# A change to a kernel

A Trainium2 kernel in Tile for eight cores. Each change is traced through the code before it is run; then its result is given, and at the end why.

## The inputs

From the reference program:

~~~python
D_MODEL = 1024
BATCH = 1
SEQ = 1024
DEPTH = 1
DEC_BATCH = 1
DEC_SEQ = 256
PAST_LEN = 128
F32 = jnp.float32
N_MIXERS = 4
EXPAND = 2
E_WIDTH = EXPAND * D_MODEL
NORM_EPS = 1e-6
CHUNK = 64
HG_DK = 128
HG_HEADS = E_WIDTH // HG_DK
HG_DV = E_WIDTH // HG_HEADS
HY_EMB = 33
HY_BANDS = (HY_EMB - 1) // 2
HY_FH = 64
HY_INNER = 2
HY_SHORT = 3
HY_FAST_DECAY = 0.3
HY_SLOW_DECAY = 1.5
HY_TARGET = 1e-2
HY_FILTER_SCALE = 0.05
RT_HEADS = 4
RT_QK = D_MODEL
RT_DK = RT_QK // RT_HEADS
RT_DV = E_WIDTH // RT_HEADS
RT_ROPE_BASE = 10000.0
LRU_CONV = 4
LRU_BLOCKS = 16
LRU_BS = E_WIDTH // LRU_BLOCKS
LRU_C = 8.0
N_HG = len(range(0, DEPTH, N_MIXERS))
N_HY = len(range(1, DEPTH, N_MIXERS))
N_RT = len(range(2, DEPTH, N_MIXERS))
N_LRU = len(range(3, DEPTH, N_MIXERS))
kernel_name = 'hybrid_bidir_interleaved_encoder'
~~~

The reference program's inputs, by name, type and shape, before any split over the cores:

~~~text
x_prompt: bfloat16 [1, 1024, 1024]
x_sample: bfloat16 [1, 256, 1024]
c_prompt: bfloat16 [1, 1024]
c_sample: bfloat16 [1, 1024]
ada_w: bfloat16 [1, 1024, 3072]
ada_b: bfloat16 [1, 3072]
norm_g: bfloat16 [1, 1024]
final_g: bfloat16 [1024]
hg_lb: bfloat16 [2, 2048]
hg_w_in: bfloat16 [1, 1024, 10240]
hg_norm_g: bfloat16 [1, 128]
hg_w_out: bfloat16 [1, 2048, 1024]
hy_w_in: bfloat16 [0, 1024, 8192]
hy_b_in: bfloat16 [0, 8192]
hy_conv_w: bfloat16 [0, 3, 6144]
hy_conv_b: bfloat16 [0, 6144]
hy_f_w1: bfloat16 [0, 33, 64]
hy_f_b1: bfloat16 [0, 64]
hy_f_w2: bfloat16 [0, 2, 64, 64]
hy_f_b2: bfloat16 [0, 2, 64]
hy_f_wout: bfloat16 [0, 64, 4096]
hy_f_freq: bfloat16 [0, 64]
hy_skip: bfloat16 [0, 2048]
hy_w_out: bfloat16 [0, 2048, 1024]
rt_w_in: bfloat16 [0, 1024, 6144]
rt_gn_g: bfloat16 [0, 2048]
rt_w_out: bfloat16 [0, 2048, 1024]
lru_w_in: bfloat16 [0, 1024, 4096]
lru_conv_w: bfloat16 [0, 4, 2048]
lru_conv_b: bfloat16 [0, 2048]
lru_gate_w: bfloat16 [0, 2, 2, 16, 128, 128]
lru_gate_b: bfloat16 [0, 2, 2, 2048]
lru_lambda: bfloat16 [0, 2, 2048]
lru_w_out: bfloat16 [0, 2048, 1024]
~~~

## The kernel

This version passes the check below.

~~~python
from contextlib import ExitStack
import numpy as np
import ml_dtypes
import concourse.bass as bass
import concourse.tile as tile
from concourse import mybir
from concourse.libnrt import TRN2_NUM_CORES_PER_NODE, ArmIdentity, PhysicalAddress, get_dma_mask_from_physical
from concourse.kernels.custom_comms.mesh import tile_mesh_allgather_device, tile_mesh_alltoall_device
F32 = mybir.dt.float32
BF16 = mybir.dt.bfloat16
U16 = mybir.dt.uint16
ACT = mybir.ActivationFunctionType
ALU = mybir.AluOpType
ALL8 = ("core_a", "core_b", "hbm")
GROUPS = [list(range(8))]
D = 1024
NTOK = 1280
NBLK = 10
NCH = 20
KT = 8
QSCALE = 2.0 ** -6
ONESV = 2.0 ** 12 / 128.0
EPS = 1e-6
TGS = [(0, 256), (256, 256), (512, 512), (1024, 256)]
WGS = [(0, 512, (0, 1)), (512, 512, (2,)), (1024, 256, (3,))]
TG_OF = [0, 0, 1, 1, 2, 2, 2, 2, 3, 3]
SQ_ENG = "avavavavav"
SET_E = "natural_log_exp_and_others"
SET_S = "sigmoid_and_others"
def input_shard_spec():
    return {
        "ada_w": (None, None, ALL8),
        "ada_b": (None, ALL8),
        "hg_lb": (None, ALL8),
    }
def weave(main, side, start=0, every=1):
    side = list(side)
    for i, m in enumerate(main):
        m()
        if i >= start:
            for _ in range(every):
                if side:
                    side.pop(0)()
    for s in side:
        s()
def kernel(tc: tile.TileContext, ins: dict, outs: list) -> None:
    nc = tc.nc
    xp, xs = ins["x_prompt"], ins["x_sample"]
    w_in, w_out = ins["hg_w_in"], ins["hg_w_out"]
    ident_np = np.eye(128, dtype=ml_dtypes.bfloat16)
    s_i, t_i = np.meshgrid(np.arange(128), np.arange(128), indexing="ij")
    m_f = (s_i <= t_i).astype(np.uint16)
    m_b = (s_i >= t_i).astype(np.uint16)
    mask_np = np.stack([m_f, m_b], axis=1)
    sel_np = ((s_i % 32) == (t_i % 32)).astype(np.float32)
    ident_d = nc.inline_tensor(ident_np, name="ident_c")
    mask_d = nc.inline_tensor(np.ascontiguousarray(mask_np), name="mask_c")
    sel_d = nc.inline_tensor(sel_np, name="sel_c")
    pid = nc.sync.partition_id()
    with ExitStack() as es:
        pool = lambda name, bufs, **kw: es.enter_context(tc.tile_pool(name=name, bufs=bufs, **kw))
        cst = pool("cst", 1)
        wk = pool("wk", 2)
        wp = pool("wp", 1)
        psA = pool("psA", 3, space=bass.MemoryType.PSUM)
        psS = pool("psS", 2, space=bass.MemoryType.PSUM)
        psU = pool("psU", 2, space=bass.MemoryType.PSUM)
        psO = pool("psO", 1, space=bass.MemoryType.PSUM)
        es.enter_context(tc.manual_schedule(engines={mybir.EngineType.PE, mybir.EngineType.Activation, mybir.EngineType.DVE}))
        nc.scalar.preload_act_table_set(SET_E)
        sgp = pool("sgp", 1)
        early_es = ExitStack()
        ep = early_es.enter_context(tc.tile_pool(name="early", bufs=1))
        cT = cst.tile([128, 2, 8], BF16, name="cT")
        nc.sync.dma_start(out=cT[:, 0, :], in_=ins["c_prompt"][0, :].rearrange("(p k) -> p k", p=128))
        nc.sync.dma_start(out=cT[:, 1, :], in_=ins["c_sample"][0, :].rearrange("(p k) -> p k", p=128))
        adaw = ep.tile([128, 8, 384], BF16, name="adaw")
        nc.sync.dma_start(out=adaw[:], in_=ins["ada_w"][0].rearrange("(p k) c -> p k c", p=128))
        ident = cst.tile([128, 128], BF16, name="ident")
        nc.sync.dma_start(out=ident[:], in_=ident_d[:, :])
        vecs = cst.tile([128, 128], BF16, name="vecs")
        nc.vector.memset(vecs[:], 0.0)
        nc.sync.dma_start(out=vecs[0:8, :], in_=ins["norm_g"][0].rearrange("(k p) -> k p", p=128))
        nc.sync.dma_start(out=vecs[8:11, :], in_=ins["ada_b"][0].rearrange("(k p) -> k p", p=128))
        nc.sync.dma_start(out=vecs[11:15, :], in_=ins["hg_lb"][:, :].rearrange("l (k p) -> (l k) p", p=128))
        nc.sync.dma_start(out=vecs[15:16, :], in_=ins["hg_norm_g"][:, :])
        xt = [ep.tile([128, D], BF16, name=f"x{b}") for b in range(NBLK)]
        wseg = {}
        def load_x(b0, b1):
            for b in range(b0, b1):
                src = xp[0, b * 128:(b + 1) * 128, :] if b < 8 else xs[0, (b - 8) * 128:(b - 7) * 128, :]
                nc.sync.dma_start(out=xt[b][:], in_=src)
        def load_w(sname, seg):
            w = wp.tile([128, 8, 256], BF16, name=f"w_{sname}", tag=f"w_{sname}")
            nc.sync.dma_start(
                out=w[:],
                in_=w_in[0][:, bass.ds(pid * 256 + seg * 2048, 256)].rearrange("(k p) c -> p k c", p=128),
            )
            wseg[sname] = w
        load_x(0, 2)
        load_w("ff", 1)
        load_x(2, 4)
        load_w("fb", 2)
        load_x(4, 10)
        load_w("q", 0)
        load_w("z", 4)
        load_w("v", 3)
        mask = cst.tile([128, 2, 128], U16, name="mask")
        nc.sync.dma_start(out=mask[:], in_=mask_d[:, :, :])
        sel = cst.tile([128, 128], F32, name="sel")
        nc.sync.dma_start(out=sel[:], in_=sel_d[:, :])
        wo_v = w_out[0].rearrange("(r h p) c -> p h r c", h=2, p=128)
        wo0 = cst.tile([128, 8, D], BF16, name="wo0")
        for i in range(2):
            nc.sync.dma_start(out=wo0[:, 4 * i:4 * i + 4, :], in_=wo_v[:, 0, 4 * i:4 * i + 4, :])
        epst = cst.tile([128, 1], F32, name="epst")
        nc.vector.memset(epst[:], EPS)
        ce = cst.tile([128, 16], F32, name="ce")
        nc.scalar.activation(ce[:], cT[:].rearrange("p a b -> p (a b)"), ACT.Exp, scale=-1.0)
        nc.vector.tensor_scalar(ce[:], ce[:], 1.0, None, ALU.add)
        nc.vector.reciprocal(ce[:], ce[:])
        cs = cst.tile([128, 2, 8], BF16, name="cs")
        nc.vector.tensor_tensor(cs[:].rearrange("p a b -> p (a b)"), ce[:], cT[:].rearrange("p a b -> p (a b)"), ALU.mult)
        aps = psS.tile([128, 8], F32, name="aps", tag="s")
        for j in range(3):
            for k in range(8):
                nc.tensor.matmul(aps[:, 2 * j:2 * j + 2], lhsT=adaw[:, k, 128 * j:128 * j + 128], rhs=cs[:, :, k],
                                 start=(k == 0), stop=(k == 7))
        vps = psS.tile([128, 128], BF16, name="vps", tag="s")
        nc.tensor.transpose(vps[:], vecs[:], ident[:])
        vv = cst.tile([128, 16], F32, name="vv")
        nc.vector.tensor_copy(vv[:], vps[:, 0:16])
        adam = cst.tile([128, 3, 2], F32, name="adam")
        nc.vector.tensor_tensor(adam[:], aps[:, 0:6].rearrange("p (a b) -> p a b", b=2),
                                vv[:, 8:11].unsqueeze(2).to_broadcast([128, 3, 2]), ALU.add)
        modr = cst.tile([128, 8, 6], F32, name="modr")
        tile_mesh_allgather_device(tc, modr[:], adam[:].rearrange("p a b -> p (a b)"), "R p f -> S p R f", replica_groups=GROUPS)
        mod = modr[:].rearrange("p r (j s) -> p (r j) s", s=2)
        amul = cst.tile([128, 8, 2], F32, name="amul")
        shf = cst.tile([128, 8, 2], F32, name="shf")
        def modulation():
            nc.vector.scalar_tensor_tensor(amul[:], mod[:, 8:16, :], 1.0, vv[:, 0:8].unsqueeze(2).to_broadcast([128, 8, 2]),
                                           ALU.add, ALU.mult)
            nc.vector.tensor_copy(shf[:], mod[:, 0:8, :])
        lbt = cst.tile([128, 4, 2], F32, name="lbt")
        lb = cst.tile([128, 2], F32, name="lb")
        oml = cst.tile([128, 2], F32, name="oml")
        noml = cst.tile([128, 2], F32, name="noml")
        ngs = cst.tile([128, 1], F32, name="ngs")
        mx, e0, e1, sm = (lbt[:, i, :] for i in range(4))
        def lower_bound_exp():
            l0, l1 = vv[:, 11:13], vv[:, 13:15]
            nc.vector.tensor_tensor(mx, l0, l1, ALU.max)
            nc.vector.tensor_tensor(e0, l0, mx, ALU.subtract)
            nc.vector.tensor_tensor(e1, l1, mx, ALU.subtract)
            nc.scalar.activation(lbt[:, 1:3, :], lbt[:, 1:3, :], ACT.Exp)
        def lower_bound():
            nc.vector.tensor_tensor(sm, e0, e1, ALU.add)
            nc.vector.reciprocal(sm, sm)
            nc.vector.tensor_tensor(lb[:], e0, sm, ALU.mult)
            nc.vector.tensor_tensor(oml[:], e1, sm, ALU.mult)
            nc.vector.tensor_scalar(noml[:], oml[:], -1.0, None, ALU.mult)
            nc.vector.tensor_scalar(ngs[:], vv[:, 15:16], 1.0 / QSCALE, None, ALU.mult)
        ps_rot = [(psA, "a"), (psS, "s"), (psU, "u"), (psO, "o")]
        rot = [0, 0, 0, 1, 1, 2, 2, 3]
        hT = [cst.tile([128, 8, n], BF16, name=f"hT{gi}", tag=f"hT{gi}") for gi, (t0, n) in enumerate(TGS)]
        dgs = {}
        ss = cst.tile([128, NBLK], F32, name="ss")
        def square(b):
            junk = ep.tile([128, D], BF16, name="junk", tag="junk", bufs=3)
            if SQ_ENG[b] == "a":
                nc.scalar.activation(junk[:], xt[b][:], ACT.Square, accum_out=ss[:, b:b + 1])
            else:
                eng = nc.vector if SQ_ENG[b] == "v" else nc.gpsimd
                eng.scalar_tensor_tensor(junk[:], xt[b][:], 1.0, xt[b][:], ALU.mult, ALU.mult, accum_out=ss[:, b:b + 1])
        mhalf = cst.tile([128, 8], F32, name="mhalf")
        nc.gpsimd.memset(mhalf[:], -0.5)
        def rstd(b0, b1, on_pool=False):
            r = ss[:, b0:b1]
            if on_pool:
                nc.gpsimd.tensor_scalar(r, r, 1.0 / D, EPS, ALU.mult, ALU.add)
                nc.gpsimd.tensor_tensor(r, r, mhalf[:, 0:b1 - b0], ALU.pow)
            else:
                nc.scalar.activation(r, r, ACT.Ln, scale=1.0 / D, bias=epst[:])
                nc.scalar.activation(r, r, ACT.Exp, scale=-0.5)
            for b in range(b0, b1):
                dg = ep.tile([128, 128], BF16, name="dg", tag="dg", bufs=10)
                nc.vector.tensor_scalar(dg[:], ident[:], ss[:, b:b + 1], None, ALU.mult)
                dgs[b] = dg
        xcnt = [0]
        def xT_group(gi, k, wide):
            t0, n = TGS[gi]
            nb = n // 128
            sq = 0 if gi < 3 else 1
            if wide:
                pp, tg = ps_rot[rot[xcnt[0] % 8]]
            else:
                pp, tg = ps_rot[(1, 1, 2, 2, 3)[xcnt[0] % 5]]
            ps = pp.tile([128, 512], F32, name="xps", tag=tg)
            xcnt[0] += 1
            for j in range(nb):
                nc.tensor.matmul(ps[:, 128 * j:128 * j + 128], lhsT=xt[t0 // 128 + j][:, 128 * k:128 * k + 128],
                                 rhs=dgs[t0 // 128 + j][:], start=True, stop=True)
            if k % 2 == 0:
                nc.scalar.activation(hT[gi][:, k, :], ps[:, 0:n], ACT.Identity, scale=amul[:, k, sq:sq + 1], bias=shf[:, k, sq:sq + 1])
            else:
                nc.vector.tensor_scalar(hT[gi][:, k, :], ps[:, 0:n], amul[:, k, sq:sq + 1], shf[:, k, sq:sq + 1], ALU.mult, ALU.add)
        square(0)
        square(1)
        rstd(0, 2)
        lower_bound_exp()
        modulation()
        for k in range(8):
            xT_group(0, k, True)
        square(2)
        square(3)
        rstd(2, 4)
        lower_bound()
        ones = cst.tile([128, 128], BF16, name="ones")
        nc.gpsimd.memset(ones[:], ONESV)
        rmask = cst.tile([128, 640], BF16, name="rmask")
        nc.gpsimd.memset(rmask[:], 1.0)
        nc.gpsimd.memset(rmask[:].rearrange("p (c j) -> p c j", j=32)[:, :, 0:1], 0.0)
        sgs = {(h, d): sgp.tile([128, NTOK], F32, name=f"sg{h}{d}", tag=f"sg{h}{d}") for h in range(2) for d in range(2)}
        def proj_mm(w, c0, gi):
            n = TGS[gi][1]
            ps = psA.tile([128, 512], F32, name="ps", tag="a")
            for k in range(8):
                nc.tensor.matmul(ps[:, 0:n], lhsT=w[:, k, c0:c0 + 128], rhs=hT[gi][:, k, :], start=(k == 0), stop=(k == 7))
            return ps[:, 0:n]
        def p_f(h, d, gi):
            t0, n = TGS[gi]
            ps = proj_mm(wseg["ff" if d == 0 else "fb"], 128 * h, gi)
            nc.scalar.activation(sgs[h, d][:, t0:t0 + n], ps, ACT.Sigmoid)
        def proj_wide(w, c0, wi):
            ps = psA.tile([128, 512], F32, name="ps", tag="a")
            for gi in WGS[wi][2]:
                o0, n = TGS[gi][0] - WGS[wi][0], TGS[gi][1]
                for k in range(8):
                    nc.tensor.matmul(ps[:, o0:o0 + n], lhsT=w[:, k, c0:c0 + 128], rhs=hT[gi][:, k, :], start=(k == 0), stop=(k == 7))
            return ps[:, 0:WGS[wi][1]]
        qs = {}
        def p_q(h, wi):
            t0, n, _ = WGS[wi]
            if h not in qs:
                qs[h] = hd.tile([128, NTOK], BF16, name=f"qs{h}")
            ps = proj_wide(wseg["q"], 128 * h, wi)
            nc.scalar.activation(qs[h][:, t0:t0 + n], ps, ACT.Copy, scale=QSCALE)
        def q_gate(h):
            sm_ = hd.tile([128, NTOK], BF16, name="sgm", tag="sgm", bufs=2)
            nc.scalar.activation(sm_[:], qs[h][:], ACT.Sigmoid, scale=1.0 / QSCALE)
            nc.gpsimd.tensor_tensor(qs[h][:], qs[h][:], sm_[:], ALU.mult)
        zr = {}
        def p_z(h, wi):
            t0, n, _ = WGS[wi]
            if h not in zr:
                zr[h] = sgp.tile([128, NTOK], BF16, name=f"zr{h}", tag=f"sg0{h}")
            ps = proj_wide(wseg["z"], 128 * h, wi)
            nc.scalar.activation(zr[h][:, t0:t0 + n], ps, ACT.Copy)
        def z_gate(h):
            sm_ = hd.tile([128, NTOK], BF16, name="sgm", tag="sgm", bufs=2)
            nc.scalar.activation(sm_[:], zr[h][:], ACT.Sigmoid)
            nc.gpsimd.tensor_tensor(zr[h][:], zr[h][:], sm_[:], ALU.mult)
        kks = {}
        def mk_kk(h, d, eng):
            kk = sgp.tile([128, NTOK], BF16, name=f"kk{h}{d}")
            if eng == "a":
                nc.scalar.activation(kk[:], sgs[h, d][:], ACT.Identity, scale=noml[:, h:h + 1], bias=oml[:, h:h + 1])
            else:
                nc.vector.tensor_scalar(kk[:], sgs[h, d][:], noml[:, h:h + 1], oml[:, h:h + 1], ALU.mult, ALU.add)
            kks[h, d] = kk
        gb = cst.tile([128, D], BF16, name="gb")
        gbs = cst.tile([128, 256], BF16, name="gbs")
        gate16 = cst.tile([128, 2, 8], BF16, name="gate16")
        gT = cst.tile([16, 128], BF16, name="gT")
        gdram = nc.dram_tensor("gate_rows", [2, 8, 128], BF16, kind="Internal")
        def gate_rows():
            nc.vector.tensor_copy(gate16[:], mod[:, 16:24, :].rearrange("p k s -> p s k"))
            gps = psS.tile([16, 128], BF16, name="gps", tag="s")
            nc.tensor.transpose(gps[:], gate16[:].rearrange("p s k -> p (s k)"), ident[:])
            nc.vector.tensor_copy(gT[:], gps[:])
            nc.sync.dma_start(out=gdram[:, :, :].rearrange("s k p -> (s k) p"), in_=gT[:])
            nc.sync.dma_start(out=gb[:], in_=gdram[0, :, :].rearrange("k p -> (k p)").partition_broadcast(128))
            for j in range(4):
                nc.sync.dma_start(out=gbs[32 * j:32 * j + 32, :],
                                  in_=gdram[1, 2 * j:2 * j + 2, :].rearrange("k p -> (k p)").partition_broadcast(32))
        nc.scalar.preload_act_table_set(SET_S)
        P = lambda fn, *a: (lambda: fn(*a))
        p_f(0, 0, 0)
        p_f(1, 0, 0)
        for k in range(8):
            xT_group(1, k, False)
        square(4)
        square(5)
        p_f(0, 1, 0)
        square(6)
        square(7)
        p_f(1, 1, 0)
        rstd(4, 8, True)
        square(8)
        square(9)
        rstd(8, 10, True)
        weave([P(p_f, 0, 0, 1), P(p_f, 1, 0, 1), P(p_f, 0, 1, 1), P(p_f, 1, 1, 1)],
              [P(xT_group, 2, k, False) for k in range(8)], 0, 3)
        weave([P(p_f, 0, 0, 2), P(p_f, 0, 1, 2)],
              [P(xT_group, 3, k, False) for k in range(8)], 0, 4)
        p_f(0, 0, 3)
        mk_kk(0, 0, "v")
        p_f(0, 1, 3)
        mk_kk(0, 1, "v")
        p_f(1, 0, 2)
        p_f(1, 0, 3)
        mk_kk(1, 0, "v")
        p_f(1, 1, 2)
        p_f(1, 1, 3)
        mk_kk(1, 1, "v")
        early_es.close()
        main_es = ExitStack()
        hd = main_es.enter_context(tc.tile_pool(name="hd", bufs=1, reuse_waits="tile"))
        vfull = hd.tile([128, NBLK, 256], BF16, name="vfull")
        Pb, kx, gX = [[], []], [], []
        for d in range(2):
            for h in range(2):
                p = hd.tile([128, NBLK, 128], BF16, name=f"P{h}{d}")
                nc.gpsimd.memset(p[:], 0.0)
                Pb[h].append(p)
            p = hd.tile([128, NTOK], BF16, name=f"kx{d}")
            nc.gpsimd.memset(p[:], 0.0)
            kx.append(p)
            p = hd.tile([128, NCH, 32], F32, name=f"gX{d}")
            nc.gpsimd.memset(p[:, :, 31:32] if d == 0 else p[:, :, 0:1], 0.0)
            gX.append(p)
        def p_v(b2):
            ps = psA.tile([128, 512], F32, name="ps", tag="a")
            for bb in range(2):
                b = 2 * b2 + bb
                gi = TG_OF[b]
                tl = b * 128 - TGS[gi][0]
                for k in range(8):
                    nc.tensor.matmul(ps[:, 256 * bb:256 * bb + 256], lhsT=hT[gi][:, k, tl:tl + 128], rhs=wseg["v"][:, k, :],
                                     start=(k == 0), stop=(k == 7))
            nc.scalar.activation(vfull[:, 2 * b2:2 * b2 + 2, :].rearrange("p b c -> p (b c)"), ps[:], ACT.Copy)
        fl = lambda ap: ap.rearrange("p c j -> p (c j)")
        nat = lambda t: t[:].rearrange("p (c h j) -> p h c j", h=2, j=32)
        c64 = lambda t: t[:].rearrange("p (c j) -> p c j", j=64)
        b2c = lambda t: t[:].rearrange("p (b c j) -> p b c j", c=2, j=64)
        bc64 = lambda ap: ap.unsqueeze(2).to_broadcast([128, NBLK, 64])
        def gating(h, d, res):
            sg3 = c64(sgs[h, d])
            sc, bi = oml[:, h:h + 1], lb[:, h:h + 1]
            gI = hd.tile([128, NCH, 32], F32, name="gI", tag="gI", bufs=2)
            gE = hd.tile([128, NCH], F32, name="gE", tag="gE", bufs=3)
            dd = hd.tile([128, 2, NCH, 32], F32, name="dd", tag="dd", bufs=2)
            f, l = d, 1 - d
            lr = hd.tile([128, 2, NCH], F32, name="lr", tag="lr", bufs=2)
            lq = hd.tile([128, 3, NBLK], F32, name="lq", tag="lq", bufs=2)
            x1 = hd.tile([128, NBLK, 2], BF16, name="x1", tag="x1", bufs=2)
            x2 = hd.tile([128, NBLK, 2], BF16, name="x2", tag="x2", bufs=2)
            x3 = hd.tile([128, 2, NBLK], BF16, name="x3", tag="x3", bufs=2)
            ww = hd.tile([128, NBLK], F32, name="ww", tag=f"ww{d}", bufs=2)
            two = lambda ap: ap.rearrange("p (b c) -> p b c", c=2)
            ctx = {}
            def s1():
                if d == 0:
                    nc.scalar.activation(gI[:], sg3[:, :, 32:64], ACT.Ln, scale=sc, bias=bi)
                    nc.vector.tensor_tensor_scan(fl(dd[:, 1]), rmask[:], fl(gI[:]), 0.0, ALU.mult, ALU.add)
                else:
                    nc.scalar.activation(gI[:], sg3[:, :, 0:32], ACT.Ln, scale=sc, bias=bi)
                    nc.vector.tensor_tensor_scan(fl(dd[:, 0])[:, ::-1], rmask[:], fl(gI[:])[:, ::-1], 0.0, ALU.mult, ALU.add)
            def s2():
                if d == 0:
                    nc.scalar.activation(gX[0][:, :, 0:31], sg3[:, :, 1:32], ACT.Ln, scale=sc, bias=bi)
                    nc.scalar.activation(gE[:], sg3[:, :, 0], ACT.Ln, scale=sc, bias=bi)
                    nc.vector.tensor_tensor_scan(fl(dd[:, 0])[:, ::-1], rmask[:], fl(gX[0][:])[:, ::-1], 0.0, ALU.mult, ALU.subtract)
                    e1_, e2_ = dd[:, 1, :, 31], dd[:, 0, :, 0]
                else:
                    nc.scalar.activation(gX[1][:, :, 1:32], sg3[:, :, 32:63], ACT.Ln, scale=sc, bias=bi)
                    nc.scalar.activation(gE[:], sg3[:, :, 63], ACT.Ln, scale=sc, bias=bi)
                    nc.vector.tensor_tensor_scan(fl(dd[:, 1]), rmask[:], fl(gX[1][:]), 0.0, ALU.mult, ALU.subtract)
                    e1_, e2_ = dd[:, 0, :, 0], dd[:, 1, :, 31]
                nc.vector.tensor_tensor(lr[:, 0, :], gE[:], e2_, ALU.subtract)
                nc.vector.tensor_tensor(lr[:, 1, :], e1_, lr[:, 0, :], ALU.add)
                e1b, r2b, wb = two(e1_), two(lr[:, 0, :]), two(lr[:, 1, :])
                nc.vector.tensor_tensor(lq[:, 0, :], e1b[:, :, f], wb[:, :, l], ALU.add)
                nc.vector.tensor_tensor(lq[:, 1, :], r2b[:, :, l], wb[:, :, f], ALU.add)
                nc.vector.tensor_tensor(lq[:, 2, :], wb[:, :, f], wb[:, :, l], ALU.add)
                ctx["e1"] = e1b
                ddf = dd[:].rearrange("p h c j -> p (h c j)")
                nc.vector.tensor_scalar(ddf, ddf, -86.0, 86.0, ALU.max, ALU.min)
            def s3():
                ei = hd.tile([128, NTOK], BF16, name="ei", tag="ei")
                nc.scalar.activation(nat(ei), dd[:], ACT.Exp, scale=-1.0)
                nc.scalar.activation(x1[:], ctx["e1"], ACT.Exp)
                nc.scalar.activation(x3[:], lq[:, 0:2, :], ACT.Exp)
                nc.scalar.activation(ww[:], lq[:, 2, :], ACT.Exp)
                nc.scalar.activation(x2[:], two(lr[:, 0, :]), ACT.Exp)
                kt = hd.tile([128, NTOK], BF16, name=f"kt{d}", tag=f"kt{d}")
                kb = hd.tile([128, NTOK], BF16, name=f"kb{d}", tag=f"kb{d}")
                khx = hd.tile([128, NBLK, 64], BF16, name=f"khx{d}", tag=f"khx{d}")
                nc.vector.tensor_tensor(kt[:], kks[h, d][:], ei[:], ALU.mult)
                nc.vector.tensor_tensor(b2c(kb)[:, :, f], b2c(kt)[:, :, f], bc64(x3[:, 0, :]), ALU.mult)
                nc.vector.tensor_tensor(b2c(kb)[:, :, l], b2c(kt)[:, :, l], bc64(x1[:, :, l]), ALU.mult)
                nc.gpsimd.tensor_copy(nat(kx[d])[:, d], nat(kt)[:, d])
                nc.gpsimd.tensor_tensor(khx[:], b2c(kt)[:, :, f], bc64(x1[:, :, f]), ALU.mult)
                res.update(kt=kt, kb=kb, khx=khx, ww=ww)
            def s4():
                ee = hd.tile([128, NTOK], BF16, name="ee", tag="ee", bufs=2)
                nc.scalar.activation(nat(ee), dd[:], ACT.Exp)
                ctx["ee"] = ee
            def s5():
                qt = hd.tile([128, NTOK], BF16, name=f"qt{d}", tag=f"qt{d}")
                qb = hd.tile([128, NTOK], BF16, name=f"qb{d}", tag=f"qb{d}", bufs=2)
                qhx = hd.tile([128, NBLK, 64], BF16, name=f"qhx{d}", tag=f"qhx{d}")
                nc.vector.tensor_tensor(qt[:], qs[h][:], ctx["ee"][:], ALU.mult)
                nc.gpsimd.tensor_tensor(qhx[:], b2c(qt)[:, :, l], bc64(x2[:, :, l]), ALU.mult)
                nc.gpsimd.tensor_tensor(b2c(qb)[:, :, f], b2c(qt)[:, :, f], bc64(x2[:, :, f]), ALU.mult)
                nc.gpsimd.tensor_tensor(b2c(qb)[:, :, l], b2c(qt)[:, :, l], bc64(x3[:, 1, :]), ALU.mult)
                res.update(qt=qt, qb=qb, qhx=qhx)
            return [s1, s2, s3, s4, s5]
        BG = ((0, 4), (4, 4), (8, 2))
        def att_kT(h, g):
            steps = []
            for d in range(2):
                kT = hd.tile([128, NBLK, 128], BF16, name=f"kT{d}", tag=f"kT{d}", bufs=1)
                g[d]["kT"] = kT
                for b0, nb in ((8, 2), (0, 4), (4, 4)) if d == 0 else ((8, 2), (4, 4), (0, 4)):
                    def f(d=d, b0=b0, nb=nb, kT=kT):
                        tp = psS.tile([128, 512], BF16, name="tp", tag="s")
                        for j in range(nb):
                            nc.tensor.transpose(tp[:, 128 * j:128 * j + 128], g[d]["kb"][:, 128 * (b0 + j):128 * (b0 + j) + 128], ident[:])
                        nc.scalar.activation(kT[:, b0:b0 + nb, :].rearrange("p b c -> p (b c)"), tp[:, 0:128 * nb], ACT.Copy)
                    steps.append(f)
            return steps
        def att_state(h, g):
            Sp = [hd.tile([128, NBLK, 128], BF16, name=f"Sp{d}", tag=f"Sp{d}") for d in range(2)]
            for d in range(2):
                g[d]["Sp"] = Sp[d]
            steps = []
            for bls in (((8, 0, 1, 2), (9, 7, 6, 5)), ((3, 4, 5, 6), (4, 3, 2, 1))):
                for d in range(2):
                    def fn(bl=bls[d], d=d):
                        ups = psU.tile([128, 4, 128], F32, name="ups", tag="u")
                        for jj, b in enumerate(bl):
                            nc.tensor.matmul(ups[:, jj], lhsT=g[d]["kT"][:, b, :], rhs=vfull[:, b, 128 * h:128 * h + 128], start=True, stop=True)
                        for i, b in enumerate(bl):
                            U = ups[:, i, :]
                            if b in ((0, 8) if d == 0 else (7, 9)):
                                nc.vector.tensor_copy(Sp[d][:, b, :], U)
                            else:
                                prv = b - 1 if d == 0 else b + 1
                                nc.vector.scalar_tensor_tensor(Sp[d][:, b, :], Sp[d][:, prv, :], g[d]["ww"][:, b:b + 1], U, ALU.mult, ALU.add)
                    steps.append(fn)
            return steps
        half = lambda ap, hf: ap.rearrange("p (c h j) -> p h c j", h=2, j=32)[:, hf]
        def att_scores(h, g):
            steps = []
            for d in range(2):
                for b0, nb in ((8, 2), (0, 4), (4, 4)):
                    def f(b0=b0, nb=nb, d=d):
                        f, l = d, 1 - d
                        sp = psS.tile([128, 512], F32, name="sps", tag="s")
                        for j in range(nb):
                            b = b0 + j
                            spb = sp[:, 128 * j:128 * j + 128]
                            for keys, hf in ((g[d]["kt"], 1 - d), (kx[d], d)):
                                for c in range(2):
                                    cs_ = slice(128 * b + 64 * c, 128 * b + 64 * c + 64)
                                    hs = slice(128 * b + 64 * c + 32 * hf, 128 * b + 64 * c + 32 * hf + 32)
                                    nc.tensor.matmul(spb[64 * c:64 * c + 64, 64 * c + 32 * hf:64 * c + 32 * hf + 32],
                                                     lhsT=keys[:, cs_], rhs=g[d]["qt"][:, hs], start=True, stop=True, skip_group_check=True)
                            sl_ = slice(128 * b + 64 * l, 128 * b + 64 * l + 64)
                            sf_ = slice(128 * b + 64 * f, 128 * b + 64 * f + 64)
                            cr = [(f, l, g[d]["khx"][:, b, :], g[d]["qhx"][:, b, :]),
                                  (l, f, g[d]["kb"][:, sl_], g[d]["qb"][:, sf_])]
                            for (rc_, cc_, lh, rh) in (cr if f == 0 else cr[::-1]):
                                nc.tensor.matmul(spb[64 * rc_:64 * rc_ + 64, 64 * cc_:64 * cc_ + 64], lhsT=lh, rhs=rh,
                                                 start=True, stop=True, skip_group_check=True)
                        nc.vector.copy_predicated(Pb[h][d][:, b0:b0 + nb, :], mask[:, d, :].unsqueeze(1).to_broadcast([128, nb, 128]), sp[:, 0:128 * nb].rearrange("p (b c) -> p b c", c=128))
                    steps.append(f)
            return steps
        og = [cst.tile([128, 8, 160], BF16, name="og0"), None]
        def og_view(h, b0, nb):
            return og[h][:, b0:b0 + nb, 0:128] if b0 < 8 else og[h][:, :, 128:160]
        def att_out(h, g, zg, banks):
            steps = []
            for i, (b0, nb) in enumerate(((8, 2), (0, 4), (4, 4))):
                n = 128 * nb
                pp, tg = banks[i]
                st = {}
                def fo_(b0=b0, nb=nb, n=n, pp=pp, tg=tg, st=st):
                    ops = pp.tile([128, 512], F32, name="ops", tag=tg)
                    for j in range(nb):
                        b = b0 + j
                        mms = []
                        for d in range(2):
                            mms.append((128 * j, 128, vfull[:, b, 128 * h:128 * h + 128], Pb[h][d][:, b, :]))
                        for d in range(2):
                            if b not in ((0, 8) if d == 0 else (7, 9)):
                                prv = b - 1 if d == 0 else b + 1
                                mms.append((128 * j, 128, g[d]["Sp"][:, prv, :], g[d]["qb"][:, 128 * b:128 * b + 128]))
                        for i, (o0, w, l, r) in enumerate(mms):
                            nc.tensor.matmul(ops[:, o0:o0 + w], lhsT=l, rhs=r, start=(i == 0), stop=(i == len(mms) - 1), skip_group_check=True)
                    o2 = wk.tile([128, 512], BF16, name="o2", tag="o2")
                    nc.scalar.activation(o2[:, 0:n], ops[:, 0:n], ACT.Square)
                    st.update(ops=ops, o2=o2)
                def fn_(b0=b0, nb=nb, n=n, st=st):
                    ms = psS.tile([128, 512], F32, name="ms", tag="s")
                    nc.tensor.matmul(ms[:, 0:n], lhsT=ones[:], rhs=st["o2"][:, 0:n], start=True, stop=True)
                    lnm = wk.tile([128, 512], F32, name="lnm", tag="sgt")
                    nc.scalar.activation(lnm[:, 0:n], ms[:, 0:n], ACT.Ln, bias=epst[:])
                    rs = wk.tile([128, 512], BF16, name="rs", tag="rs")
                    nc.scalar.activation(rs[:, 0:n], lnm[:, 0:n], ACT.Exp, scale=-0.5)
                    t = 128 if b0 < 8 else 32
                    v3 = lambda ap: ap.rearrange("p (s t) -> p s t", t=t)
                    nc.vector.scalar_tensor_tensor(og_view(h, b0, nb), v3(st["oz"][:, 0:n]), ngs[:], v3(rs[:, 0:n]), ALU.mult, ALU.mult)
                def fz_(b0=b0, n=n, st=st):
                    oz = wk.tile([128, 512], BF16, name="oz", tag="oz")
                    nc.vector.tensor_tensor(oz[:, 0:n], st["ops"][:, 0:n], zg[:, 128 * b0:128 * b0 + n], ALU.mult)
                    st.update(oz=oz)
                steps.append((fo_, fn_, fz_))
            return steps
        nc.scalar.preload_act_table_set(SET_E)
        gA, gB = [{}, {}], [{}, {}]
        a0, a1 = gating(0, 0, gA[0]), gating(0, 1, gA[1])
        b0_, b1_ = gating(1, 0, gB[0]), gating(1, 1, gB[1])
        kTA, kTB = att_kT(0, gA), att_kT(1, gB)
        a0[0]()
        a0[1]()
        p_q(0, 0)
        a1[0]()
        a1[1]()
        p_q(0, 1)
        p_q(0, 2)
        gate_rows()
        a0[2]()
        p_q(1, 0)
        a0[3]()
        p_q(1, 1)
        p_q(1, 2)
        a1[2]()
        p_z(0, 0)
        a1[3]()
        p_z(0, 1)
        kTA[0]()
        kTA[1]()
        kTA[2]()
        p_z(0, 2)
        b0_[0]()
        p_z(1, 0)
        b0_[1]()
        kTA[3]()
        p_z(1, 1)
        kTA[4]()
        kTA[5]()
        p_z(1, 2)
        nc.scalar.preload_act_table_set(SET_S)
        q_gate(0)
        p_v(0)
        q_gate(1)
        p_v(1)
        a0[4]()
        a1[4]()
        z_gate(0)
        p_v(2)
        z_gate(1)
        p_v(3)
        nc.scalar.preload_act_table_set(SET_E)
        stA, scA = att_state(0, gA), att_scores(0, gA)
        outA = att_out(0, gA, zr[0], ((psO, "o"), (psA, "a"), (psA, "a")))
        b1_[0]()
        b1_[1]()
        p_v(4)
        stA[0]()
        scA[0]()
        scA[1]()
        scA[2]()
        b0_[2]()
        b0_[3]()
        stA[1]()
        scA[3]()
        scA[4]()
        scA[5]()
        b0_[4]()
        stA[2]()
        b1_[2]()
        stA[3]()
        b1_[3]()
        kTB[0]()
        kTB[1]()
        kTB[2]()
        b1_[4]()
        outA[0][0]()
        outA[0][2]()
        stB, scB = att_state(1, gB), att_scores(1, gB)
        outA[1][0]()
        outA[1][2]()
        outA[0][1]()
        stB[0]()
        outA[2][0]()
        outA[2][2]()
        outA[1][1]()
        kTB[3]()
        kTB[4]()
        kTB[5]()
        outA[2][1]()
        stB[1]()
        rc = [cst.tile([128, 8, 160], BF16, name=f"rc{h}", tag=f"hT{h}") for h in range(2)]
        og[1] = cst.tile([128, 8, 160], BF16, name="og1", tag="hT3")
        tile_mesh_alltoall_device(tc, rc[0][:], og[0][:], replica_groups=GROUPS)
        wo1 = []
        for i, tg in enumerate(("ff", "fb", "q", "v")):
            w = wp.tile([128, 2, D], BF16, name=f"wo1_{i}", tag=f"w_{tg}")
            nc.sync.dma_start(out=w[:], in_=wo_v[:, 1, 2 * i:2 * i + 2, :])
            wo1.append(w)
        wsel = lambda h, R: wo0[:, R, :] if h == 0 else wo1[R // 2][:, R % 2, :]
        yp = {}
        def op_prompt(h, R):
            if not yp:
                for hf in range(2):
                    yp[hf] = psA.tile([128, 512], F32, name="ps", tag="a")
            for hf in range(2):
                nc.tensor.matmul(yp[hf][:], lhsT=rc[h][:, R, 0:128], rhs=wsel(h, R)[:, 512 * hf:512 * hf + 512],
                                 start=(h == 0 and R == 0), stop=(h == 1 and R == 7))
        def op_sample(h):
            if "s" not in yp:
                yp["s"] = psA.tile([128, 512], F32, name="ps", tag="a")
            for R in range(8):
                for j in range(4):
                    nc.tensor.matmul(yp["s"][32 * j:32 * j + 32, 0:256], lhsT=rc[h][:, R, 128:160], rhs=wsel(h, R)[:, 256 * j:256 * j + 256],
                                     start=(h == 0 and R == 0), stop=(h == 1 and R == 7), skip_group_check=True)
        outB = att_out(1, gB, zr[1], ((psO, "o"), (psU, "u"), (psU, "u")))
        fill = [P(op_prompt, 0, R) for R in range(8)] + [P(op_sample, 0)]
        def fpop(n):
            for _ in range(n):
                if fill:
                    fill.pop(0)()
        stB[2]()
        for f_ in scB[0:3]:
            f_()
        stB[3]()
        for f_ in scB[3:6]:
            f_()
        o0, o1, o2_ = outB
        o0[0](); o0[2](); o1[0](); o1[2](); o0[1](); o2_[0](); o2_[2](); fpop(2); o1[1](); fpop(2); o2_[1]()
        fpop(9)
        tile_mesh_alltoall_device(tc, rc[1][:], og[1][:], replica_groups=GROUPS)
        main_es.close()
        lt = es.enter_context(tc.tile_pool(name="late", bufs=1, reuse_waits="tile"))
        xown = lt.tile([128, D], BF16, name="xown")
        nc.sync.dma_start(out=xown[:], in_=xp[0][bass.ds(pid * 128, 128), :])
        xsown = lt.tile([128, 256], BF16, name="xsown")
        fing = lt.tile([128, D], BF16, name="fing")
        nc.sync.dma_start(out=fing[:], in_=ins["final_g"][:].partition_broadcast(128))
        fings = lt.tile([128, 256], BF16, name="fings")
        for j in range(4):
            nc.sync.dma_start(out=xsown[32 * j:32 * j + 32, :], in_=xs[0][bass.ds(pid * 32, 32), 256 * j:256 * j + 256])
            nc.sync.dma_start(out=fings[32 * j:32 * j + 32, :],
                              in_=ins["final_g"][256 * j:256 * j + 256].partition_broadcast(32))
        yr = lt.tile([128, 1280], F32, name="yr")
        fo = lt.tile([128, 1280], BF16, name="fo")
        fss = lt.tile([128, 4], F32, name="fss")
        every = lt.tile([128, 7, 1280], BF16, name="every")
        nc.gpsimd.memset(every[:], 0.0)
        junk = lt.tile([128, D], BF16, name="junk")
        yf = lt.tile([128, 1280], F32, name="yf")
        op_sample(1)
        cs_ = slice(1024, 1280)
        nc.vector.tensor_tensor(yr[:, cs_], yp["s"][:, 0:256], gbs[:], ALU.mult)
        nc.vector.tensor_tensor(yr[:, cs_], yr[:, cs_], xsown[:], ALU.add)
        nc.scalar.activation(junk[:, 0:256], yr[:, cs_], ACT.Square, accum_out=fss[:, 2:3])
        nc.vector.tensor_tensor(yf[:, cs_], yr[:, cs_], fings[:], ALU.mult)
        for R in range(4):
            op_prompt(1, R)
        sps = psS.tile([128, 512], F32, name="sps", tag="s")
        nc.tensor.matmul(sps[:, 0:1], lhsT=sel[:], rhs=fss[:, 2:3], start=True, stop=True)
        for R in range(4, 8):
            op_prompt(1, R)
        nc.scalar.activation(fss[:, 3:4], sps[:, 0:1], ACT.Ln, scale=1.0 / D, bias=epst[:])
        nc.scalar.activation(fss[:, 3:4], fss[:, 3:4], ACT.Exp, scale=-0.5)
        nc.vector.tensor_scalar(fo[:, cs_], yf[:, cs_], fss[:, 3:4], None, ALU.mult)
        for hf in range(2):
            sl = slice(512 * hf, 512 * hf + 512)
            nc.vector.tensor_tensor(yr[:, sl], yp[hf][:], gb[:, sl], ALU.mult)
            nc.vector.tensor_tensor(yr[:, sl], yr[:, sl], xown[:, sl], ALU.add)
            nc.scalar.activation(junk[:, sl], yr[:, sl], ACT.Square, accum_out=fss[:, hf:hf + 1])
        nc.vector.tensor_tensor(yf[:, 0:512], yr[:, 0:512], fing[:, 0:512], ALU.mult)
        nc.vector.tensor_tensor(fss[:, 0:1], fss[:, 0:1], fss[:, 1:2], ALU.add)
        nc.scalar.activation(fss[:, 0:1], fss[:, 0:1], ACT.Ln, scale=1.0 / D, bias=epst[:])
        nc.scalar.activation(fss[:, 0:1], fss[:, 0:1], ACT.Exp, scale=-0.5)
        nc.scalar.activation(fo[:, 0:512], yf[:, 0:512], ACT.Copy, scale=fss[:, 0:1])
        nc.vector.scalar_tensor_tensor(fo[:, 512:1024], yr[:, 512:1024], fss[:, 0:1], fing[:, 512:1024], ALU.mult, ALU.mult)
        with tc.collective(replica_groups=GROUPS, shared_outs=[every[:]], sems=1) as cc:
            (recv,) = cc.sems
            for arm in tc.SwitchCoreId([mybir.EngineType.Pool], n=TRN2_NUM_CORES_PER_NODE):
                rank = arm.logical % 8
                root = arm.logical - rank
                phys = {ArmIdentity(k, n=128).logical: k for k in range(128)}
                mask_of = lambda r: get_dma_mask_from_physical(phys[root + r], phys[root])
                if rank == 0:
                    cc.wait_entry_barrier(synchronizes=[every[:]])
                    cc.wait_inc(recv, sum(mask_of(r).bit_count() for r in range(1, 8)), acquire=[every[:]])
                else:
                    to = PhysicalAddress.from_phys(phys[root], node_id=arm.node_id_4)
                    cc.remote_dma(every[:, rank - 1, :], fo[:], remote_sem=recv, pid=to.pnc, routing_id=to.rid,
                                  dma_engine_mask=mask_of(rank))
        op_, os_ = outs[0][0], outs[1][0]
        nc.sync.dma_start(out=op_[0:128, :], in_=fo[:, 0:1024])
        for j in range(4):
            nc.sync.dma_start(out=os_[0:32, 256 * j:256 * j + 256], in_=fo[32 * j:32 * j + 32, cs_])
        nc.sync.dma_start(out=op_[128:1024, :].rearrange("(r t) d -> t r d", t=128), in_=every[:, :, 0:1024])
        for j in range(4):
            nc.sync.dma_start(out=os_[32:256, 256 * j:256 * j + 256].rearrange("(r t) d -> t r d", t=32),
                              in_=every[32 * j:32 * j + 32, :, cs_])
~~~

## The check

Each version is built for the chip and then run in the instruction-level simulator with its race detector on. The run must end, and the outputs must be finite and agree with the reference within bounds. A version can fail by a data race, a semaphore race, a deadlock, NaN or inf, wrong values, a read of memory that it has not written, or a refusal by the build. The simulator fills memory that was never written with NaN and refuses most reads of bytes that still belong to an earlier tile. Tile gives a tile its slot at its first write; tiles of one tag take their slots in the order in which the code first writes them, while other ready work may be reordered; a deadlock over slots is found when the kernel is built.

## Change 1, to the kernel above

~~~diff
--- before.py
+++ after.py
@@ -110,9 +110,6 @@
         sel = cst.tile([128, 128], F32, name="sel")
         nc.sync.dma_start(out=sel[:], in_=sel_d[:, :])
         wo_v = w_out[0].rearrange("(r h p) c -> p h r c", h=2, p=128)
-        wo0 = cst.tile([128, 8, D], BF16, name="wo0")
-        for i in range(2):
-            nc.sync.dma_start(out=wo0[:, 4 * i:4 * i + 4, :], in_=wo_v[:, 0, 4 * i:4 * i + 4, :])
         epst = cst.tile([128, 1], F32, name="epst")
         nc.vector.memset(epst[:], EPS)
         ce = cst.tile([128, 16], F32, name="ce")
@@ -247,20 +244,20 @@
             ps = proj_wide(wseg["q"], 128 * h, wi)
             nc.scalar.activation(qs[h][:, t0:t0 + n], ps, ACT.Copy, scale=QSCALE)
         def q_gate(h):
-            sm_ = hd.tile([128, NTOK], BF16, name="sgm", tag="sgm", bufs=2)
+            sm_ = hd.tile([128, NTOK], BF16, name="sgm", tag="sgm")
             nc.scalar.activation(sm_[:], qs[h][:], ACT.Sigmoid, scale=1.0 / QSCALE)
-            nc.gpsimd.tensor_tensor(qs[h][:], qs[h][:], sm_[:], ALU.mult)
+            nc.vector.tensor_tensor(qs[h][:], qs[h][:], sm_[:], ALU.mult)
         zr = {}
         def p_z(h, wi):
             t0, n, _ = WGS[wi]
             if h not in zr:
-                zr[h] = sgp.tile([128, NTOK], BF16, name=f"zr{h}", tag=f"sg0{h}")
+                zr[h] = hd.tile([128, NTOK], BF16, name=f"zr{h}")
             ps = proj_wide(wseg["z"], 128 * h, wi)
             nc.scalar.activation(zr[h][:, t0:t0 + n], ps, ACT.Copy)
         def z_gate(h):
-            sm_ = hd.tile([128, NTOK], BF16, name="sgm", tag="sgm", bufs=2)
+            sm_ = hd.tile([128, NTOK], BF16, name="sgm", tag="sgm")
             nc.scalar.activation(sm_[:], zr[h][:], ACT.Sigmoid)
-            nc.gpsimd.tensor_tensor(zr[h][:], zr[h][:], sm_[:], ALU.mult)
+            nc.vector.tensor_tensor(zr[h][:], zr[h][:], sm_[:], ALU.mult)
         kks = {}
         def mk_kk(h, d, eng):
             kk = sgp.tile([128, NTOK], BF16, name=f"kk{h}{d}")
@@ -304,6 +301,7 @@
               [P(xT_group, 2, k, False) for k in range(8)], 0, 3)
         weave([P(p_f, 0, 0, 2), P(p_f, 0, 1, 2)],
               [P(xT_group, 3, k, False) for k in range(8)], 0, 4)
+        gate_rows()
         p_f(0, 0, 3)
         mk_kk(0, 0, "v")
         p_f(0, 1, 3)
@@ -318,15 +316,15 @@
         main_es = ExitStack()
         hd = main_es.enter_context(tc.tile_pool(name="hd", bufs=1, reuse_waits="tile"))
         vfull = hd.tile([128, NBLK, 256], BF16, name="vfull")
-        Pb, kx, gX = [[], []], [], []
+        Pb, kx, gX = [[], []], [[], []], []
         for d in range(2):
             for h in range(2):
                 p = hd.tile([128, NBLK, 128], BF16, name=f"P{h}{d}")
                 nc.gpsimd.memset(p[:], 0.0)
                 Pb[h].append(p)
-            p = hd.tile([128, NTOK], BF16, name=f"kx{d}")
-            nc.gpsimd.memset(p[:], 0.0)
-            kx.append(p)
+                p = hd.tile([128, NTOK], BF16, name=f"kx{h}{d}")
+                nc.gpsimd.memset(p[:], 0.0)
+                kx[h].append(p)
             p = hd.tile([128, NCH, 32], F32, name=f"gX{d}")
             nc.gpsimd.memset(p[:, :, 31:32] if d == 0 else p[:, :, 0:1], 0.0)
             gX.append(p)
@@ -354,9 +352,9 @@
             f, l = d, 1 - d
             lr = hd.tile([128, 2, NCH], F32, name="lr", tag="lr", bufs=2)
             lq = hd.tile([128, 3, NBLK], F32, name="lq", tag="lq", bufs=2)
-            x1 = hd.tile([128, NBLK, 2], BF16, name="x1", tag="x1", bufs=2)
-            x2 = hd.tile([128, NBLK, 2], BF16, name="x2", tag="x2", bufs=2)
-            x3 = hd.tile([128, 2, NBLK], BF16, name="x3", tag="x3", bufs=2)
+            x1 = hd.tile([128, NBLK, 2], BF16, name="x1", tag="x1", bufs=4)
+            x2 = hd.tile([128, NBLK, 2], BF16, name="x2", tag="x2", bufs=4)
+            x3 = hd.tile([128, 2, NBLK], BF16, name="x3", tag="x3", bufs=4)
             ww = hd.tile([128, NBLK], F32, name="ww", tag=f"ww{d}", bufs=2)
             two = lambda ap: ap.rearrange("p (b c) -> p b c", c=2)
             ctx = {}
@@ -394,17 +392,17 @@
                 nc.scalar.activation(x3[:], lq[:, 0:2, :], ACT.Exp)
                 nc.scalar.activation(ww[:], lq[:, 2, :], ACT.Exp)
                 nc.scalar.activation(x2[:], two(lr[:, 0, :]), ACT.Exp)
-                kt = hd.tile([128, NTOK], BF16, name=f"kt{d}", tag=f"kt{d}")
+                kt = hd.tile([128, NTOK], BF16, name=f"kt{d}", tag=f"kt{d}", bufs=2)
                 kb = hd.tile([128, NTOK], BF16, name=f"kb{d}", tag=f"kb{d}")
-                khx = hd.tile([128, NBLK, 64], BF16, name=f"khx{d}", tag=f"khx{d}")
+                khx = hd.tile([128, NBLK, 64], BF16, name=f"khx{d}", tag=f"khx{d}", bufs=2)
                 nc.vector.tensor_tensor(kt[:], kks[h, d][:], ei[:], ALU.mult)
                 nc.vector.tensor_tensor(b2c(kb)[:, :, f], b2c(kt)[:, :, f], bc64(x3[:, 0, :]), ALU.mult)
                 nc.vector.tensor_tensor(b2c(kb)[:, :, l], b2c(kt)[:, :, l], bc64(x1[:, :, l]), ALU.mult)
-                nc.gpsimd.tensor_copy(nat(kx[d])[:, d], nat(kt)[:, d])
+                nc.gpsimd.tensor_copy(nat(kx[h][d])[:, d], nat(kt)[:, d])
                 nc.gpsimd.tensor_tensor(khx[:], b2c(kt)[:, :, f], bc64(x1[:, :, f]), ALU.mult)
                 res.update(kt=kt, kb=kb, khx=khx, ww=ww)
             def s4():
-                ee = hd.tile([128, NTOK], BF16, name="ee", tag="ee", bufs=2)
+                ee = hd.tile([128, NTOK], BF16, name="ee", tag="ee", bufs=4)
                 nc.scalar.activation(nat(ee), dd[:], ACT.Exp)
                 ctx["ee"] = ee
             def s5():
@@ -412,7 +410,7 @@
                 qb = hd.tile([128, NTOK], BF16, name=f"qb{d}", tag=f"qb{d}", bufs=2)
                 qhx = hd.tile([128, NBLK, 64], BF16, name=f"qhx{d}", tag=f"qhx{d}")
                 nc.vector.tensor_tensor(qt[:], qs[h][:], ctx["ee"][:], ALU.mult)
-                nc.gpsimd.tensor_tensor(qhx[:], b2c(qt)[:, :, l], bc64(x2[:, :, l]), ALU.mult)
+                (nc.vector if h == 0 else nc.gpsimd).tensor_tensor(qhx[:], b2c(qt)[:, :, l], bc64(x2[:, :, l]), ALU.mult)
                 nc.gpsimd.tensor_tensor(b2c(qb)[:, :, f], b2c(qt)[:, :, f], bc64(x2[:, :, f]), ALU.mult)
                 nc.gpsimd.tensor_tensor(b2c(qb)[:, :, l], b2c(qt)[:, :, l], bc64(x3[:, 1, :]), ALU.mult)
                 res.update(qt=qt, qb=qb, qhx=qhx)
@@ -462,7 +460,7 @@
                         for j in range(nb):
                             b = b0 + j
                             spb = sp[:, 128 * j:128 * j + 128]
-                            for keys, hf in ((g[d]["kt"], 1 - d), (kx[d], d)):
+                            for keys, hf in ((g[d]["kt"], 1 - d), (kx[h][d], d)):
                                 for c in range(2):
                                     cs_ = slice(128 * b + 64 * c, 128 * b + 64 * c + 64)
                                     hs = slice(128 * b + 64 * c + 32 * hf, 128 * b + 64 * c + 32 * hf + 32)
@@ -471,14 +469,14 @@
                             sl_ = slice(128 * b + 64 * l, 128 * b + 64 * l + 64)
                             sf_ = slice(128 * b + 64 * f, 128 * b + 64 * f + 64)
                             cr = [(f, l, g[d]["khx"][:, b, :], g[d]["qhx"][:, b, :]),
-                                  (l, f, g[d]["kb"][:, sl_], g[d]["qb"][:, sf_])]
+                                  (l, f, g[d]["khx"][:, b, :], g[d]["qhx"][:, b, :])]
                             for (rc_, cc_, lh, rh) in (cr if f == 0 else cr[::-1]):
                                 nc.tensor.matmul(spb[64 * rc_:64 * rc_ + 64, 64 * cc_:64 * cc_ + 64], lhsT=lh, rhs=rh,
                                                  start=True, stop=True, skip_group_check=True)
                         nc.vector.copy_predicated(Pb[h][d][:, b0:b0 + nb, :], mask[:, d, :].unsqueeze(1).to_broadcast([128, nb, 128]), sp[:, 0:128 * nb].rearrange("p (b c) -> p b c", c=128))
                     steps.append(f)
             return steps
-        og = [cst.tile([128, 8, 160], BF16, name="og0"), None]
+        og = [None, None]
         def og_view(h, b0, nb):
             return og[h][:, b0:b0 + nb, 0:128] if b0 < 8 else og[h][:, :, 128:160]
         def att_out(h, g, zg, banks):
@@ -524,95 +522,79 @@
         a0, a1 = gating(0, 0, gA[0]), gating(0, 1, gA[1])
         b0_, b1_ = gating(1, 0, gB[0]), gating(1, 1, gB[1])
         kTA, kTB = att_kT(0, gA), att_kT(1, gB)
-        a0[0]()
-        a0[1]()
+        def run(*fs):
+            for f_ in fs:
+                f_()
+        run(a0[0], a0[1])
         p_q(0, 0)
-        a1[0]()
-        a1[1]()
+        run(a1[0], a1[1])
         p_q(0, 1)
         p_q(0, 2)
-        gate_rows()
-        a0[2]()
+        run(a0[2], a0[3])
         p_q(1, 0)
-        a0[3]()
+        run(b0_[0], b0_[1])
         p_q(1, 1)
         p_q(1, 2)
-        a1[2]()
+        run(a1[2], a1[3])
         p_z(0, 0)
-        a1[3]()
         p_z(0, 1)
-        kTA[0]()
-        kTA[1]()
-        kTA[2]()
+        run(b1_[0], b1_[1])
         p_z(0, 2)
-        b0_[0]()
+        run(*kTA[0:3])
         p_z(1, 0)
-        b0_[1]()
-        kTA[3]()
+        run(b0_[2])
         p_z(1, 1)
-        kTA[4]()
-        kTA[5]()
+        run(b0_[3])
         p_z(1, 2)
+        run(*kTA[3:6])
+        p_v(0)
+        run(b1_[2])
+        p_v(1)
+        run(b1_[3])
+        p_v(2)
         nc.scalar.preload_act_table_set(SET_S)
         q_gate(0)
-        p_v(0)
+        p_v(3)
+        run(a0[4], a1[4])
         q_gate(1)
-        p_v(1)
-        a0[4]()
-        a1[4]()
+        p_v(4)
+        stA, scA = att_state(0, gA), att_scores(0, gA)
+        stB, scB = att_state(1, gB), att_scores(1, gB)
+        outA = att_out(0, gA, zr[0], ((psO, "o"), (psA, "a"), (psA, "a")))
+        outB = att_out(1, gB, zr[1], ((psO, "o"), (psU, "u"), (psU, "u")))
+        run(stA[0], stA[1])
+        run(*scA[0:3])
         z_gate(0)
-        p_v(2)
+        run(stA[2], stA[3])
+        run(*scA[3:6])
+        run(b0_[4])
         z_gate(1)
-        p_v(3)
         nc.scalar.preload_act_table_set(SET_E)
-        stA, scA = att_state(0, gA), att_scores(0, gA)
-        outA = att_out(0, gA, zr[0], ((psO, "o"), (psA, "a"), (psA, "a")))
-        b1_[0]()
-        b1_[1]()
-        p_v(4)
-        stA[0]()
-        scA[0]()
-        scA[1]()
-        scA[2]()
-        b0_[2]()
-        b0_[3]()
-        stA[1]()
-        scA[3]()
-        scA[4]()
-        scA[5]()
-        b0_[4]()
-        stA[2]()
-        b1_[2]()
-        stA[3]()
-        b1_[3]()
-        kTB[0]()
-        kTB[1]()
-        kTB[2]()
-        b1_[4]()
+        run(*kTB[0:3])
+        og[0] = cst.tile([128, 8, 160], BF16, name="og0", tag="hT2")
         outA[0][0]()
         outA[0][2]()
-        stB, scB = att_state(1, gB), att_scores(1, gB)
         outA[1][0]()
         outA[1][2]()
+        run(b1_[4])
         outA[0][1]()
-        stB[0]()
         outA[2][0]()
         outA[2][2]()
+        run(stB[0])
         outA[1][1]()
-        kTB[3]()
-        kTB[4]()
-        kTB[5]()
+        run(*kTB[3:6])
+        run(stB[1])
         outA[2][1]()
-        stB[1]()
         rc = [cst.tile([128, 8, 160], BF16, name=f"rc{h}", tag=f"hT{h}") for h in range(2)]
         og[1] = cst.tile([128, 8, 160], BF16, name="og1", tag="hT3")
         tile_mesh_alltoall_device(tc, rc[0][:], og[0][:], replica_groups=GROUPS)
-        wo1 = []
-        for i, tg in enumerate(("ff", "fb", "q", "v")):
-            w = wp.tile([128, 2, D], BF16, name=f"wo1_{i}", tag=f"w_{tg}")
-            nc.sync.dma_start(out=w[:], in_=wo_v[:, 1, 2 * i:2 * i + 2, :])
-            wo1.append(w)
-        wsel = lambda h, R: wo0[:, R, :] if h == 0 else wo1[R // 2][:, R % 2, :]
+        wo = {}
+        for h, tgs in ((0, ("sg00", "sg01", "sg10", "sg11")), (1, ("w_ff", "w_fb", "w_q", "w_v"))):
+            for i, tg in enumerate(tgs):
+                w = (sgp if h == 0 else wp).tile([128, 2, D], BF16, name=f"wo{h}_{i}", tag=tg)
+                nc.sync.dma_start(out=w[:], in_=wo_v[:, h, 2 * i:2 * i + 2, :])
+                wo[h, i] = w
+        wsel = lambda h, R: wo[h, R // 2][:, R % 2, :]
         yp = {}
         def op_prompt(h, R):
             if not yp:
@@ -628,7 +610,6 @@
                 for j in range(4):
                     nc.tensor.matmul(yp["s"][32 * j:32 * j + 32, 0:256], lhsT=rc[h][:, R, 128:160], rhs=wsel(h, R)[:, 256 * j:256 * j + 256],
                                      start=(h == 0 and R == 0), stop=(h == 1 and R == 7), skip_group_check=True)
-        outB = att_out(1, gB, zr[1], ((psO, "o"), (psU, "u"), (psU, "u")))
         fill = [P(op_prompt, 0, R) for R in range(8)] + [P(op_sample, 0)]
         def fpop(n):
             for _ in range(n):
~~~

### Trace

1. The hunks in order.
 - `wo0` and its two loads leave `cst` (16384 B per partition).
 - `q_gate`/`z_gate`: `sgm` drops to one slot and the multiply moves to VectorE. `zr` moves from `sgp` tags `sg0{h}` to `hd`.
 - `gate_rows()` moves ahead of `p_f(0, 0, 3)`.
 - `kx` becomes one tile per (h, d), four memsets.
 - `x1`, `x2`, `x3` get 4 slots, `kt` and `khx` 2 per d, `ee` 4. `qhx` goes to VectorE for h = 0.
 - Scores: the keys become `kx[h][d]`, and the second cross block reads `khx`/`qhx` in place of `kb`/`qb`.
 - `og[0]` takes tag `hT2`.
 - The steps of the main phase are reordered.
 - `wo0`/`wo1` become `wo[h, i]`, in tags `sg00..sg11` and `w_ff, w_fb, w_q, w_v`. `outB` is built earlier.

2. The `wo` tiles. Each is 2·1024·2 = 4096 B. An `sg` slot holds 1280·4 = 5120 B and a `w_` slot 8·256·2 = 4096 B, so the shapes fit. The readers of `sgs` are `mk_kk` and gating steps s1 and s2; the last is `b1_[1]`, long before the loads. `zr` no longer sits in `sg00`/`sg01`. `w_q` is last read in `p_q(1, 2)` and `w_v` in `p_v(4)`, both earlier. For h = 0, i = 0..3 loads `wo_v[:, 0, 2i:2i+2, :]`, and `wsel` reads `wo[h, R // 2][:, R % 2, :]`: R = 0 gives tile 0 row 0, R = 5 gives tile 2 row 1, R = 7 gives tile 3 row 1. The loads precede the first `op_prompt` and cover every row.

3. Gates. Could one `sgm` slot form a cycle? The writers, in order, are `q_gate(0)`, `q_gate(1)`, `z_gate(0)`, `z_gate(1)`. Each ScalarE sigmoid waits for the previous VectorE multiply, which stands earlier in the code. VectorE's own predecessors also stand earlier. With ACT, DVE and PE manually ordered, every wait points backwards. The operands are bf16 in SBUF starting at partition 0, so the quadrant hazard of two SBUF inputs does not arise. `zr[0]` and `zr[1]` exist before `att_out(0, gA, zr[0], ...)` and its h = 1 partner capture them.

4. `gate_rows` early. It reads `mod[:, 16:24, :]`, which the allgather into `modr` fills; `modulation()` already consumes the same tile earlier. `gps` takes a `psS` slot whose earlier `xps` readers, ScalarE or VectorE, precede it in code. The readers of `gb` and `gbs` are at the end. No activation is involved, so the sigmoid table set then active does not matter.

5. `kx`. The loops run (d=0,h=0), (0,1), (1,0), (1,1), and `kx[h].append` gives `kx[h][d]`. Each tile is zeroed in full, then `nat(kx[h][d])[:, d]` is overwritten from `kt`. Scores for A and B read separate tiles, so B's copy cannot overwrite keys that A still needs.

6. Scores: is the replaced block a value that matters? For d = 0, f = 0 and l = 1, so `(f, l, khx, qhx)` is key rows 0–63 by query columns 64–127, which s <= t keeps. `(l, f, ...)` is key rows 64–127 by query columns 0–63, where s > t always: fully masked. For d = 1, f = 1 and l = 0: (1, 0) is kept by s >= t, and (0, 1) is masked. `copy_predicated` therefore never copies the replaced block. It is still written, so the whole-tile PSUM read meets no unwritten bytes. The operands are [128, 64] both ways, so the shape matches. The block closes by the mask.

7. Slots of the gating chain.
 - `dd` has 2: a0 and a1 take them. `b0_[0]` needs a0's, last read by `a0[3]`; the code runs `run(a0[2], a0[3])` before `run(b0_[0], b0_[1])`. `b1_[0]` needs a1's, and `run(a1[2], a1[3])` precedes it. `lr` and `lq` follow the same order, being read last in s3.
 - `gI` (2) ends in s1, `gE` (3) in s2, `ei` (1) in s3.
 - `x1`, `x2`, `x3`, `ee` have four slots for four gatings: no reuse.
 - `ww` has two per d for two heads.
 - The shared `gX[d]` is rewritten by `b0_[1]` after a0's scan, a tracked write after read.

8. `kb{d}` has only one slot. `b0_[2]` writes B's `kb0`; A's is written in its own s3 and read in `kTA[0:3]`. Scores no longer read `kb`. `run(*kTA[0:3])` stands before `run(b0_[2])`, and `run(*kTA[3:6])` before `run(b1_[2])`. That is also why step 6's substitution was needed: `scA` now runs after `b0_[2]`, and a read of A's `kb` there would have made a cycle.

9. `kT{d}`, `Sp{d}`, `qt{d}`, `qhx{d}`, one slot each. `stA[0..3]` all run before `kTB[0:3]`. All three `outA[i][0]` run before `stB[0]`, the first write of B's `Sp0`. All of `scA` runs before `b0_[4]` and `b1_[4]`. `att_state(1, gB)` being called early only makes tile objects; the slot comes at the first write. `qb` and `kt` have two slots per d, one per head.

10. Producers before consumers. `stA[0]` needs `vfull` blocks 0, 1, 2, 5–9: `p_v(0..4)` are all earlier. `scA` needs `a0[4]`, `a1[4]`, which follow `q_gate(0)`; `b0_[4]` and `b1_[4]` follow `q_gate(1)`. `stB[0]` follows `kTB[0:3]` and `stB[1]` follows `kTB[3:6]`.

11. Activation sets. The Trainium skill's ScalarE page warns that a function missing from the active set gives wrong data. Between `SET_S` and the next `SET_E` the ScalarE work is sigmoids and the Copies of `p_v(3)` and `p_v(4)`; `b1_[3]`, the last gating Exp, is before it. `outA`'s Square, Ln and Exp come after `SET_E`.

12. `og[0]` in `hT2`: 8·160·2 = 2560 B in 8192 B. `hT2` is last read by `p_v(3)`, before. `og_view` indexes `og[h]` when called, first in `outA[0][1]`, after the assignment. Blocks 8–9 fill columns 128–159, blocks 0–7 columns 0–127: all written before the exchange.

13. PSUM. `outA` still holds one `psO` and two `psA` tiles, `p_v` is finished by then, and `yp` comes after `fz_` of all three. `stB[0]` and `stB[1]` rotate two `psU` slots already drained by VectorE.

14. Space, per partition with 32 B rounding. `cst`: hT 20480 + others 6752 = 27232. `wk` 10240, `wp` 20480, `sgp` 20480 + 10240 = 30720. Subtotal 88672.
 `hd`: vfull 5120, P 10240, kx 10240, gX 5120, qs 5120, sgm 2560, zr 5120, gI 5120, dd 10240, ei 2560, kt 10240, kb 5120, khx 5120, ee 10240, qt 5120, qb 10240, qhx 2560, kT 5120, Sp 5120 = 120320; small tiles 1888. Total 122208.
 Sum 210880 against 208 KiB = 212992: 2112 B remain. The SBUF page of the Trainium skill gives that usable figure as approximate. Any SBUF scratch of the mesh helpers is not printed, so the margin is thin but positive.

15. Weighing. No fault follows from any step. The riskiest access is `b0_[2]` writing the single `kb0` slot before `scA`; it closes with `(l, f, g[d]["khx"][:, b, :], g[d]["qhx"][:, b, :])` together with `run(*kTA[0:3])` ahead of it. The remaining doubt is the space margin at build. The forecast is a pass.

Verdict before the run: it passes the check (chance of passing: 87 in 100).

### Result

The version passed the check.

## Why change 1 passed

A near version deadlocked:

~~~text
concourse.bass_interp.DeadlockException: Deadlock detected!
Tile kb0_931 (needed by I-934, InstTensorTensor from kernel.py::399) is waiting for a slot of tag 'kb0' (without tag= or offset=, a tile's tag is its name) of pool 'hd' (bufs=1); all of that tag's slots are held by kb0_764.
Tile sgm_1082 (needed by I-1083, InstActivation from kernel.py::248) is waiting for a slot of tag 'sgm' (without tag= or offset=, a tile's tag is its name) of pool 'hd' (bufs=1); all of that tag's slots are held by sgm_1047.
If the tiles on a line above must be live at the same time, raise bufs= for their tag or give some of them another tag.
[cut]
~~~

From that version to this one:

~~~diff
--- before.py
+++ after.py
@@ -470,5 +470,5 @@
                             sf_ = slice(128 * b + 64 * f, 128 * b + 64 * f + 64)
                             cr = [(f, l, g[d]["khx"][:, b, :], g[d]["qhx"][:, b, :]),
-                                  (l, f, g[d]["kb"][:, sl_], g[d]["qb"][:, sf_])]
+                                  (l, f, g[d]["khx"][:, b, :], g[d]["qhx"][:, b, :])]
                             for (rc_, cc_, lh, rh) in (cr if f == 0 else cr[::-1]):
                                 nc.tensor.matmul(spb[64 * rc_:64 * rc_ + 64, 64 * cc_:64 * cc_ + 64], lhsT=lh, rhs=rh,
~~~

The riskiest place is tag `kb0`, which has one slot for two heads. The new order runs `b0_[2]`, VectorE's write of head 1's `kb`, long before `scA`. What keeps it right is `(l, f, g[d]["khx"][:, b, :], g[d]["qhx"][:, b, :])`: the scores no longer read `kb`. Head 0's last reader is then `run(*kTA[0:3])`, ahead of `run(b0_[2])`.

The near version kept `g[d]["kb"][:, sl_]` there. Its message has `kb0_931`, needed by a TensorTensor, waiting for the slot held by `kb0_764`. The release needed `scA`, whose `qb` and `qt` need `a0[4]`; that needs VectorE's multiply in `q_gate(0)`, queued behind the blocked write under `manual_schedule`. The second line fits: `sgm_1082` waits for `sgm_1047`, likely the tile that multiply should read. The deciding rule, from the message and the code: a one-slot tile is freed only after its last access, here its last reader.

The original kernel ran `scA[0]` to `scA[2]` before `b0_[2]`, and `scA[3]` to `scA[5]` before `b1_[2]`.

Values survive because the replaced block is never copied. For d = 0 it is key rows 64–127 by query columns 0–63, where `s_i <= t_i` fails; for d = 1 it is the mirror block, where `s_i >= t_i` fails.

On a chip. No chip run of this version is shown, and a pass in the simulator leaves that open.

The trace in hindsight. Step 8 decided it, together with step 6: it named the cycle that a remaining `kb` read in `scA` would make, and the near version's message confirms it. Step 10 has one false detail: "`stA[0]` needs `vfull` blocks 0, 1, 2, 5–9". `stA[0]` is d = 0 and reads (8, 0, 1, 2); blocks 9, 7, 6, 5 belong to `stA[1]`. All five `p_v` calls precede both, so nothing changes. The space sum in step 14 recounts to 88672 + 122208 = 210880, leaving about 2,000 B of about 208 KiB; the pass settles that doubt, including the unprinted SBUF use of the mesh helpers on which that step had to stay open.

To carry over. When a reorder moves a write of a one-slot tag ahead of steps that used the older tile, list every reader of that older tile and check that each comes before the write. When an operand is swapped to remove such a reader, check against the mask that the block it feeds is discarded.
